# A change to a kernel

A Trainium2 kernel in raw Bass. Each change is traced through the code before it is run; then its result is given, and at the end why.

## The inputs

From the reference program:

~~~python
D_MODEL = 2048
BATCH = 1
SEQ = 256
DEPTH = 2
N_EVEN = (DEPTH + 1) // 2
N_ODD = DEPTH // 2
D_FF = 4 * D_MODEL
HEAD_DIM = 128
ROT_DIM = HEAD_DIM // 4
ROPE_THETA = 500000.0
D_RNN = D_MODEL // 2
RNN_BLOCKS = 16
RNN_BLOCK_W = D_RNN // RNN_BLOCKS
CONV_W = 4
RG_C = 8.0
H_DIL = (D_MODEL - D_RNN) // HEAD_DIM
D_DIL = H_DIL * HEAD_DIM
DIL_PATTERNS = ((128, 1), (512, 4), (2048, 16))
H_DIFF = D_MODEL // (2 * HEAD_DIM)
D_DIFF = H_DIFF * 2 * HEAD_DIM
EVEN_IN = 2 * D_RNN + 3 * D_DIL
ODD_IN = 3 * D_DIFF
BLK = 128
ALPHA = (2 * DEPTH) ** 0.25
BETA = (8 * DEPTH) ** -0.25
LN_EPS = 1e-5
RMS_EPS = 1e-5
NEG = -1e30
kernel_name = 'hybrid_rglru_dilated_diffattn_trunk'
_drawn_inputs = setup_inputs
def setup_inputs(seed: int = 0) -> dict:
    key = jax.random.key(seed)
    ks = jax.random.split(key, 24)
    f32 = jnp.float32
    def nrm(k, shape, scale):
        return jax.random.normal(k, shape, f32) * scale
    u = jax.random.uniform(ks[9], (N_EVEN, D_RNN), f32, 0.9, 0.999)
    sg = u ** (1.0 / RG_C)
    rg_lambda = jnp.log(sg) - jnp.log1p(-sg)
    return {
        'x': nrm(ks[0], (BATCH, SEQ, D_MODEL), 1.0),
        'positions': jnp.broadcast_to(jnp.arange(SEQ, dtype=jnp.int32), (BATCH, SEQ)),
        'ev_w_in': nrm(ks[1], (N_EVEN, D_MODEL, EVEN_IN), D_MODEL ** -0.5),
        'ev_conv_w': nrm(ks[2], (N_EVEN, CONV_W, D_RNN), CONV_W ** -0.5),
        'ev_conv_b': nrm(ks[3], (N_EVEN, D_RNN), 0.01),
        'ev_gate_a_w': nrm(ks[4], (N_EVEN, RNN_BLOCKS, RNN_BLOCK_W, RNN_BLOCK_W), RNN_BLOCK_W ** -0.5),
        'ev_gate_a_b': nrm(ks[5], (N_EVEN, D_RNN), 0.01),
        'ev_gate_x_w': nrm(ks[6], (N_EVEN, RNN_BLOCKS, RNN_BLOCK_W, RNN_BLOCK_W), RNN_BLOCK_W ** -0.5),
        'ev_gate_x_b': nrm(ks[7], (N_EVEN, D_RNN), 0.01),
        'ev_rg_lambda': rg_lambda,
        'ev_w_out': nrm(ks[8], (N_EVEN, D_RNN + D_DIL, D_MODEL), (D_RNN + D_DIL) ** -0.5 * BETA),
        'od_w_in': nrm(ks[10], (N_ODD, D_MODEL, ODD_IN), D_MODEL ** -0.5),
        'od_lambda_q1': nrm(ks[11], (N_ODD, HEAD_DIM), 0.1),
        'od_lambda_k1': nrm(ks[12], (N_ODD, HEAD_DIM), 0.1),
        'od_lambda_q2': nrm(ks[13], (N_ODD, HEAD_DIM), 0.1),
        'od_lambda_k2': nrm(ks[14], (N_ODD, HEAD_DIM), 0.1),
        'od_subln_g': 1.0 + nrm(ks[15], (N_ODD, 2 * HEAD_DIM), 0.02),
        'od_w_out': nrm(ks[16], (N_ODD, D_DIFF, D_MODEL), D_DIFF ** -0.5 * BETA),
        'ln_mix_g': 1.0 + nrm(ks[17], (DEPTH, D_MODEL), 0.02),
        'ln_mix_b': nrm(ks[18], (DEPTH, D_MODEL), 0.01),
        'ln_mlp_g': 1.0 + nrm(ks[19], (DEPTH, D_MODEL), 0.02),
        'ln_mlp_b': nrm(ks[20], (DEPTH, D_MODEL), 0.01),
        'mlp_w1': nrm(ks[21], (DEPTH, D_MODEL, D_FF), D_MODEL ** -0.5),
        'mlp_w2': nrm(ks[22], (DEPTH, D_FF, D_MODEL), D_FF ** -0.5 * BETA),
    }
def setup_inputs(seed=0):
    import zlib
    import numpy as np
    out = dict(_drawn_inputs(seed))
    spreads = {}
    factors = {'ev_conv_b': 8.0,
     'ev_gate_a_b': 64.0,
     'ev_gate_x_b': 64.0,
     'od_lambda_q1': 3.934,
     'od_lambda_q2': 64.0,
     'od_lambda_k2': 64.0,
     'od_subln_g': 27.005,
     'ln_mix_b': 3.41,
     'ln_mlp_b': 3.488}
    for name, (base, spread) in spreads.items():
        noise = np.random.default_rng([zlib.crc32(name.encode()), seed]).standard_normal(out[name].shape)
        drawn = base * np.exp(spread * noise) if base else spread * noise
        out[name] = __import__('jax').numpy.asarray(drawn.astype(out[name].dtype))
    for name, factor in factors.items():
        out[name] = (out[name] * factor).astype(out[name].dtype)
    return out
~~~

## The kernel

This version passes the check below. Parts that the changes do not touch are left out, as marked.

~~~python
from contextlib import ExitStack
import numpy as np
import concourse.bass as bass
from concourse import mybir
F32 = mybir.dt.float32
F32R = mybir.dt.float32r
I32 = mybir.dt.int32
ALU = mybir.AluOpType
ACT = mybir.ActivationFunctionType
AX = mybir.AxisListType
P = 128
S = 256
TOK = S // P
D = 2048
# ... lines 15 to 30 left out
CN = 512
# ... lines 32 to 43 left out
FB = D_FF // CN
GROUPS = D // CN
X_AT = (0, 8, 20, 32)
HALF_BANKS, FULL_BANKS = (4, 5, 0, 1, 6, 7, 4, 5), (0, 1, 6, 7)
N_NDVE = (0, 6, 12)
# ... lines 49 to 54 left out
PAIRED = FB // 2
# ... lines 56 to 61 left out
DOWN = PAIR_CHUNKS // 2
# ... lines 63 to 99 left out
N_OOUT = N_M0 + 4 * PAIRED - 1
N_M1 = N_OOUT + 3
def out_order(early, late):
    o = [(nb, kp, kp == early[0], False) for nb in range(3) for kp in early]
    o += [(nb, kp, False, kp == late[-1]) for nb in range(3) for kp in late]
# ... lines 105 to 116 left out
LN_PIECES = ((0, 256), (256, 1024), (1024, D))
# ... lines 118 to 140 left out
def build(nc, x, positions, ev_w_in, ev_conv_w, ev_conv_b, ev_gate_a_w, ev_gate_a_b, ev_gate_x_w,
# ... lines 142 to 150 left out
    with ExitStack() as ctx:
# ... lines 152 to 155 left out
        ps = ctx.enter_context(nc.psum_tensor("ps", [P, 8, 512], F32))
        xT = sb("xT", [P, KT, 2, S], F32R)
        yT = sb("yT", [P, KT, 2, S], F32R)
        res = sb("res", [P, TOK, D])
# ... lines 160 to 169 left out
        vs = sb("vs", [P, TOK, CN])
# ... lines 171 to 177 left out
        stats = sb("stats", [P, TOK, 4, 6])
        mv = sb("mv", [P, TOK, 2])
# ... lines 180 to 186 left out
        head_o = late[:, 6 * P:6 * P + TOK * S].rearrange("p (t n) -> p t n", t=TOK)
        ln_x = ks[:].rearrange("p a s -> p (a s)").rearrange("p (b n) -> p b n", b=2)
        gain_ps, bias_ps = (ps[:, 2 * n:2 * n + 2].rearrange("p b n -> p (b n)") for n in range(2))
        ln_half = ks[:].rearrange("p a s -> p (a s)").rearrange("p (b n) -> p b n", b=4)
# ... lines 191 to 193 left out
        turned_in = [b[:].rearrange("p a s -> p (a s)").rearrange("p (c t f i) -> p c t f i", c=NQ, t=TOK, i=QUAD)
                     for b in (cross, qs)]
        tiles_moved = ks[:].rearrange("p a s -> p (a s)").rearrange("p (t a f i) -> p t a f i", t=TOK, a=NQ, i=QUAD)
# ... lines 197 to 202 left out
        x_whole = [late[:, 0:n * CK * S].rearrange("p (e k t s) -> p e k t s", e=n, k=CK, t=TOK) for n in (N_FIRST, N_LATER)]
# ... lines 204 to 206 left out
        prod_2_4, prod_1_3 = (b[:].rearrange("p a s -> p (a s)").rearrange("p (t n) -> p t n", t=TOK) for b in (qs, ks))
# ... lines 208 to 233 left out
        s_nact, s_ndve = sem("normalised_by_scalar"), sem("normalised_by_vector")
        s_tr, s_lnx, s_xhi, s_xlo = (sem("x_tiles_turned"), sem("ln_applied"), sem("x_hi_made"),
# ... lines 236 to 286 left out
        def ln_cols(n, kt):
            at = 64 * (n % 2) + 16 * (n // 2) + kt
            return lnT[:, at:at + 1], lnT[:, at + 32:at + 33]
        @block.sync
        def _(sp):
# ... lines 292 to 305 left out
            def load_out(order, blk, w):
                for n, (nb, kp, _, _) in enumerate(order[::2]):
                    load(blk + n // PAIRS, n % PAIRS, w[kp // 2, nb])
            def mlp(layer, b0):
                def move_hidden(buf, first, last):
                    for n in range(first, last):
                        a, c = divmod(n, NQ)
# ... lines 313 to 317 left out
                def up_unit(blk, u, pairs, p):
                    q = u % PAIRS
                    load_used(blk + u // PAIRS, q, 2 * q + 1 if 0 <= u - PAIRS in SUMMED and pairs > 1 else 2 * q + 2,
                              w_pair[layer][KT_PAIR[u], pairs:PAIRED][p])
# ... lines 322 to 364 left out
                with sp.Fori(0, PAIRED - 3) as i:
                    pair_step(i)
                pair_step(PAIRED - 3)
                for v in range(2 * PAIRS):
                    if v < PAIRS:
                        down_unit(b0 + 2 * FB - 2, PAIRED - 1, v, summed=False)
                    else:
                        load(b0 + 2 * FB - 1, v % PAIRS, w_m2[layer][PAIRED * 2 - 2 + v % 2, v // 2])
# ... lines 373 to 397 left out
        def _(pool):
# ... lines 399 to 424 left out
            for n, (tok, a, b) in enumerate(FIN_POOL):
# ... lines 426 to 429 left out
                nc.gpsimd.tensor_tensor(cols, cols, gain_bias[:, 1, a:b], ALU.add).then_inc(s_fin_pool, 1)
        @block.scalar
        def _(act):
# ... lines 433 to 465 left out
            def copy_v(blk, bank):
                act.wait_ge(s_used, (blk + 1) * BLK)
                nc.scalar.activation(vs[:], ps[:, bank:bank + 2], ACT.Copy).then_inc(s_v, 1)
            def x_hi(n, j, until=0):
                m = X_AT[n] + (j if n == 0 else 4 + j)
                bank = 4 + j % 4 if n == 0 else FULL_BANKS[j - 4]
                act.wait_ge(s_tr, m + 1)
                if n == 0:
                    nc.scalar.activation(xT[:, 2 * j:2 * j + 2, 0], ps[:, bank].rearrange("p (a s) -> p a s", a=2),
                                         ACT.Copy).then_inc(s_xhi, 1)
                    return
                if j >= 6:
                    act.wait_ge(s_xlo, m - 1)
                else:
                    act.wait_ge(s_xlo, X_AT[n] + 2 * j - 2)
                if until:
                    act.wait_ge(s_used, until)
                for i in range(2):
                    g, b = ln_cols(n - 1, 2 * j + i)
                    ins = nc.scalar.activation(ln_x[:, j % 2, i * S:(i + 1) * S], ps[:, bank, i * S:(i + 1) * S],
                                               ACT.Identity, scale=g, bias=b)
                ins.then_inc(s_lnx, 1)
                act.wait_ge(s_lnx, m - 7)
                nc.scalar.activation(xT[:, 2 * j:2 * j + 2, 0], ln_x[:, j % 2].rearrange("p (a s) -> p a s", a=2),
# ... lines 490 to 504 stand in the diff
            def first_lead():
                for j in range(2):
                    x_hi(0, j)
                    split_hi(B_EIN, j)
                for j in range(2, 8):
                    split_hi(B_EIN, j)
                    x_hi(0, j)
                split_hi(B_EIN, 8)
                split_hi(B_EIN, 9)
            def root(n, tok):
                act.wait_ge(s_var, 2 * n + tok + 1)
                nc.scalar.activation(std[:, tok:tok + 1], mv[:, tok, 1:2], ACT.Sqrt, bias=eps).then_inc(s_std, 1)
# ... lines 517 to 525 stand in the diff
                lead_hi(blk, 6, 0)
                half_hi(n + 1, 6)
                half_hi(n + 1, 7)
                x_hi(n + 1, 4, until=blk * BLK + 1)
                lead_hi(blk, 7, 0)
                x_hi(n + 1, 5, until=blk * BLK + 1)
                x_hi(n + 1, 6, until=blk * BLK + 2)
                split_hi(blk, 8)
                x_hi(n + 1, 7, until=blk * BLK + 2)
                split_hi(blk, 9)
            def last_layer_norm():
                def normalise(tok):
                    act.wait_ge(s_shift, tok + 1)
                    for row, a, b in FIN_POOL:
                        if row == tok:
                            nc.scalar.activation(res[:, tok, a:b], res[:, tok, a:b], ACT.Identity,
                                                 scale=rstd[:, tok:tok + 1], bias=shift[:, tok:tok + 1]).then_inc(s_nact, 1)
                act.wait_ge(s_gb, 128)
                act.wait_ge(s_block_tr, 2 * FB)
                nc.scalar.activation(gain_ps, gain_bias[:, 0, 0:2 * CN], ACT.Copy).then_inc(s_gb_ps, 1)
                nc.scalar.activation(bias_ps, gain_bias[:, 1, 0:2 * CN], ACT.Copy).then_inc(s_gb_ps, 1)
                root(3, 0)
                normalise(0)
                act.wait_ge(s_bn, 31)
                nc.scalar.activation(ps[:, 4], gain_bias[:, 0, 2 * CN:3 * CN], ACT.Copy).then_inc(s_gb_ps, 1)
# ... lines 551 to 553 left out
            def exps(idx, views):
                act.wait_ge(s_neg, idx + 1)
                for view, a, b in views:
                    ins = nc.scalar.activation(view, view, ACT.Exp, bias=neg_max[:, a, b:b + 1],
# ... lines 558 to 562 left out
            def even_start(c):
                if c == 12:
                    act.wait_ge(s_ang, 1)
                    nc.scalar.activation(rope[0:ROT, 0], ang, ACT.Sin, scale=0.5)
                    nc.scalar.activation(rope[0:ROT, 1], ang, ACT.Sin).then_inc(s_sin, 1)
                if c == 18:
                    act.wait_ge(s_abs, 1)
                    nc.scalar.activation(sp_k[:, 1], sp_k[:, 0], ACT.Exp, scale=-1.0).then_inc(s_eabs, 1)
# ... lines 571 to 579 left out
            def first_tap(g):
                act.wait_ge(s_turned, 2 * (5 + 2 * g))
                for f in range(4):
                    ft = 4 * g + f
                    ins = nc.scalar.activation(x_conv[:, f], x_rnn[:, f], ACT.Identity,
                                               scale=evT[:, 24 + ft:25 + ft], bias=evT[:, 32 + ft:33 + ft])
                ins.then_inc(s_tap, 1)
            def sigmoids(g, r):
                act.wait_ge(s_gate, 2 * g + r + 1)
                for f in (2 * r, 2 * r + 1):
                    ft, bank = 4 * g + f, 6 + f % 2
                    nc.scalar.activation(gate_r[:, f], ps[:, bank, 0:S], ACT.Sigmoid, bias=evT[:, 40 + ft:41 + ft])
                    ins = nc.scalar.activation(gate_i[:, f], ps[:, bank, S:2 * S], ACT.Sigmoid,
                                               bias=evT[:, 48 + ft:49 + ft])
                ins.then_inc(s_sig, 1)
            def decay_tanh(g):
                act.wait_ge(s_k8, 1)
                act.wait_ge(s_sig, 2 * g + 2)
                for f in range(4):
                    col = 4 * g + f
                    nc.scalar.activation(rnn_t[:, f], gate_r[:, f], ACT.Tanh, scale=sp_k[:, 2, col:col + 1]).then_inc(s_tanh, 1)
            def decay_exp(g):
                act.wait_ge(s_tanh, 8 * g + 4)
                for f in range(4):
                    col = 4 * g + f
                    nc.scalar.activation(gate_r[:, f], gate_r[:, f], ACT.Exp, scale=sp_k[:, 3, col:col + 1]).then_inc(s_tanh, 1)
# ... lines 606 to 614 left out
            def even_events(c):
                for s0, h0 in SLOTS:
                    s, r = divmod(c - s0 - 3, 3)
# ... lines 618 to 652 left out
            def mlp(n, b0):
# ... lines 654 to 703 left out
                def pair_step(i, last=False):
                    blk = i * PAIR_BLOCKS + (b0 + 2 + PAIR_BLOCKS)
                    turn = i + layer * (PAIRED - 2)
# ... lines 707 to 736 left out
                with act.Fori(0, PAIRED - 3) as i:
                    pair_step(i)
                pair_step(PAIRED - 3, last=True)
# ... lines 740 to 752 left out
            def squares(idx, bank):
                act.wait_ge(s_O, idx + 1)
                for q in range(2):
                    ins = nc.scalar.activation(head_o[:, q], ps[:, bank, q * S:(q + 1) * S], ACT.Square,
                                               scale=1.0 / 16.0, accum_out=ms[:, q:q + 1])
                ins.then_inc(s_ms, 1)
                act.wait_ge(s_ms, idx - 7)
                nc.scalar.activation(ms_std, ms, ACT.Sqrt, bias=eps).then_inc(s_msr, 1)
# ... lines 761 to 806 left out
        def _(pe):
# ... lines 808 to 829 left out
            def natural_chunk(blk, k, pair, src, kt, start, stop):
                pe.wait_ge(s_lo, blk * BLK + (k + 1))
                for tok in range(TOK):
                    toks, bank = slice(tok * P, tok * P + P), ps[:, pair[tok]]
                    for i in range(CK):
                        hi, lo = w_hi[:, k % NSPL, i], w_lo[:, k % NSPL, i]
                        nc.tensor.matmul(bank, src[:, kt + i, 0, toks], hi, start=(start and i == 0), stop=False)
                        nc.tensor.matmul(bank, src[:, kt + i, 0, toks], lo, start=False, stop=False)
                        ins = nc.tensor.matmul(bank, src[:, kt + i, 1, toks], hi, start=False,
                                               stop=(stop and i == CK - 1))
                ins.then_inc(s_used, 1)
            def natural_end(blk, src, steps):
                for tok in range(TOK):
                    toks = slice(tok * P, tok * P + P)
                    for k, (bank, kt, start, stop) in enumerate(steps, BLK - len(steps)):
                        if tok == 0:
                            pe.wait_ge(s_lo, blk * BLK + (k + 1))
                        for i in range(CK):
                            hi, lo = w_hi[:, k % NSPL, i], w_lo[:, k % NSPL, i]
                            out = ps[:, bank + tok]
                            nc.tensor.matmul(out, src[:, kt + i, 0, toks], hi, start=(start and i == 0), stop=False)
                            nc.tensor.matmul(out, src[:, kt + i, 0, toks], lo, start=False, stop=False)
                            ins = nc.tensor.matmul(out, src[:, kt + i, 1, toks], hi, start=False,
                                                   stop=(stop and i == CK - 1))
                        if tok == 1:
                            ins.then_inc(s_used, 1)
                        elif stop:
                            ins.then_inc(s_tok0, 1)
            def turn_x(n, j):
                piece = 1 if j < 1 else 2 if j < 4 else 3
                if n == 0:
                    pe.wait_ge(s_x[j], 16)
                    if j >= 4:
                        pe.wait_ge(s_xlo, j - 3)
                else:
                    pe.wait_ge(s_ndve, N_NDVE[n - 1] + 3 + piece)
                    pe.wait_ge(s_xlo, X_AT[n] + j - 1)
                bank = 4 + j % 4 if n == 0 else FULL_BANKS[j - 4]
                for i in range(2):
                    for tok in range(TOK):
                        at = (2 * j + i) * P
                        ins = nc.tensor.transpose(ps[:, bank, i * S + tok * P:i * S + tok * P + P],
                                                  res[:, tok, at:at + P], ident)
                ins.then_inc(s_tr, 1)
            def turn_half(n, m):
                tok, j = divmod(m, 4)
                pe.wait_ge(s_ndve, N_NDVE[n - 1] + 3 * tok + (1 if j < 1 else 2))
                if m >= 6:
                    pe.wait_ge(s_xlo, X_AT[n] + m - 5)
                for i in range(2):
                    at = (2 * j + i) * P
                    ins = nc.tensor.transpose(ps[:, HALF_BANKS[m], i * P:i * P + P], res[:, tok, at:at + P], ident)
                ins.then_inc(s_tr, 1)
            def three_products(out, act, hi, lo, start, stop):
                nc.tensor.matmul(out, act[0], hi, start=start, stop=False)
                nc.tensor.matmul(out, act[0], lo, start=False, stop=False)
                return nc.tensor.matmul(out, act[1], hi, start=False, stop=stop)
            def end_and_lead(n, last, steps):
                blk = last + 1
                def end_products(tok, k, i):
                    kt, start, stop = steps[k - 4]
                    act = [yT[:, kt + i, h, tok * P:tok * P + P] for h in range(2)]
                    return three_products(ps[:, 6 + tok], act, w_hi[:, k % NSPL, i], w_lo[:, k % NSPL, i],
                                          start and i == 0, stop and i == CK - 1)
                def lead_products(tok, k, i):
                    if i == 0 and tok == 0:
                        pe.wait_ge(s_lo, last * BLK + LEAD_POS[k])
                    if i == 0:
                        pe.wait_ge(s_xlo, X_AT[n] + 4 * tok + k + 1)
                    act = [xT[:, CK * k + i, h, tok * P:tok * P + P] for h in range(2)]
                    hi, lo = (spare_part(blk, k, part)[:, i * CN:i * CN + CN] for part in range(2))
                    ins = three_products(ps[:, 2 + tok], act, hi, lo, k == 0 and i == 0, False)
                    if tok == 1 and i == CK - 1:
                        ins.then_inc(s_used, 1)
                for k in range(4, BLK):
                    pe.wait_ge(s_lo, last * BLK + END_POS[k - 4])
                    for i in range(CK):
                        ins = end_products(0, k, i)
                ins.then_inc(s_tok0, 1)
                pe.wait_ge(s_added, (N_EOUT + 3, N_OOUT, N_OOUT + 3)[n - 1])
                for k in range(4, BLK):
                    end_products(1, k, 0)
                    if k == 6:
                        turn_half(n, 0)
                    end_products(1, k, 1).then_inc(s_used, 1)
                    if k == 6:
                        turn_half(n, 1)
                turn_half(n, 2)
                lead_products(0, 0, 0)
                lead_products(0, 0, 1)
                turn_half(n, 3)
                lead_products(0, 1, 0)
                lead_products(0, 1, 1)
                lead_products(0, 2, 0)
                turn_half(n, 4)
                lead_products(0, 2, 1)
                turn_half(n, 5)
                lead_products(0, 3, 0)
                lead_products(0, 3, 1)
                lead_products(1, 0, 0)
# ... lines 930 to 943 stand in the diff
                    if k < 6:
                        turn_x(n, k + 2)
            def keep_busy(count):
                for _ in range(count):
                    nc.tensor.matmul(ps[:, 0, 0:P], ident, ident, start=True, stop=True)
            def first_chunk():
                pe.wait_ge(s_xlo, 1)
                pe.wait_ge(s_hi, 1)
                for i in range(CK):
                    both = xT[:, i].rearrange("p h s -> p (h s)")
                    for f in range(4):
                        nc.tensor.matmul(ps[:, f], w_hi[:, 0, i, f * P:f * P + P], both, start=i == 0, stop=False)
                pe.wait_ge(s_lo, 1)
                for i in range(CK):
                    for f in range(4):
                        ins = nc.tensor.matmul(ps[:, f, S:2 * S], w_lo[:, 0, i, f * P:f * P + P], xT[:, i, 0],
                                               start=False, stop=False)
                ins.then_inc(s_used, 1)
            def lead():
                keep_busy(3)
                turn_x(0, 0)
                keep_busy(5)
                turn_x(0, 1)
                first_chunk()
                for k in range(BLK):
                    if k > 0:
                        pe.wait_ge(s_xlo, k + 1)
                        turned_chunk(B_EIN, k, 0)
                    if k + 2 < 8:
                        turn_x(0, k + 2)
# ... lines 974 to 1012 left out
            def even_events(c):
                for s0, h0 in SLOTS:
                    s, r = divmod(c - s0, 3)
# ... lines 1016 to 1028 left out
            for c in range(BLK, B_EOUT * BLK):
                b, k = divmod(c, BLK)
# ... lines 1031 to 1041 left out
            for n, (nb, kp, first, last) in enumerate(EVEN_OUT):
# ... lines 1043 to 1045 left out
                if first and nb == 1:
                    pe.wait_ge(s_turned, 2 * T_OIN)
                if kp == 0 and nb == 0:
                    pe.wait_ge(s_yalo, 1)
                if kp == 2 and nb == 0:
                    pe.wait_ge(s_yalo, 2)
                if first and nb == 3:
                    pe.wait_ge(s_sig, 4)
                if n < len(EVEN_OUT) - 4:
                    natural_chunk(B_EOUT, n, EVEN_PAIRS[nb], yT, CK * kp, first, last)
                    even_events(B_EOUT * BLK + n)
            end_and_lead(1, B_M0 - 1, [(CK * o[1], False, o[3]) for o in EVEN_OUT[-4:]])
            def mlp(n, b0, n0):
# ... lines 1059 to 1061 left out
                def wide_chunk(blk, k, cell, kt, starts, stop):
                    pe.wait_ge(s_lo, blk * BLK + (k + 1))
                    for tok in range(TOK):
# ... lines 1065 to 1086 left out
                def down(blk, k, pair, w, src=hT):
                    nb, quarter = divmod(k, 4)
                    pe.wait_ge(s_lo, blk * BLK + (k + 1))
                    for tok in range(TOK):
# ... lines 1091 to 1107 left out
                for k in range(2 * BLK):
                    if k in (8, 12):
                        pe.wait_ge(s_added, n0 + k // 4 - 1)
                    down(blk + 2, k, ((4, 5), (6, 7))[k // 4 % 2], in_place(FIRST_CELL[DOWN + k], k))
                def pair_step(i):
                    blk = i * PAIR_BLOCKS + (b0 + 2 + PAIR_BLOCKS)
                    turn = i + layer * (PAIRED - 2)
                    pe.wait_ge(s_block_tr, i * 2 + (h0 + 4))
                    for u, kind in enumerate(UNITS):
                        if kind == "S":
                            first, last = u == SUMMED[0], u == SUMMED[-1]
                            if first:
                                pe.wait_ge(s_sum_lo, 2 * layer + 2)
                                pe.wait_ge(s_added, i * 4 + (n0 + 3))
                            plain_products(blk, u, turn, first, last)
                            if first:
                                pe.wait_ge(s_added, i * 4 + (n0 + 4))
# ... lines 1125 to 1130 left out
                    for k in range(2 * BLK):
# ... lines 1132 to 1136 left out
                        if k in (8, 12):
                            pe.wait_ge(s_added, i * 4 + (n0 + 3 + k // 4))
                        down(blk + 2, k, ((4, 5), (6, 7))[k // 4 % 2], in_place(RING_CELL[DOWN + k], k))
                with pe.Fori(0, PAIRED - 3) as i:
                    pair_step(i)
                pair_step(PAIRED - 3)
                blk = b0 + 2 * FB - 2
                for k in range(2 * BLK - 4):
                    if k in (0, 2):
                        pe.wait_ge(s_hlo, h0 + FB - 1 + k // 2)
                    if k % 4 == 0:
                        pe.wait_ge(s_added, n0 + 4 * (PAIRED - 1) + k // 4 - 1)
                    down(blk, k, ((4, 5), (6, 7))[k // 4 % 2], [(w_hi[:, k % NSPL, i], w_lo[:, k % NSPL, i]) for i in range(CK)], hT_last)
                pe.wait_ge(s_added, n0 + 4 * (PAIRED - 1) + 2)
# ... lines 1151 to 1175 left out
            def turn_head(idx, bank):
                pe.wait_ge(s_on, idx - 7)
                for e in range(2):
                    for tok in range(TOK):
# ... lines 1180 to 1199 left out
            def odd_group(g, later=0):
                for k in range(3 * BLK):
                    j, kk = divmod(k, BLK)
# ... lines 1203 to 1218 left out
            for n, (nb, kp, first, last) in enumerate(ODD_OUT):
# ... lines 1220 to 1222 left out
                if first and nb == 2:
                    pe.wait_ge(s_v, 2 + GROUPS)
                if kp == 6 and nb == 0:
                    pe.wait_ge(s_ylo, H_DIL + H_DIFF)
                if n < len(ODD_OUT) - 4:
                    natural_chunk(B_OOUT, n, ODD_PAIRS[nb], yT, CK * kp, first, last)
# ... lines 1229 to 1232 left out
        def _(dve):
# ... lines 1234 to 1238 left out
            def spare_lo(last, k):
                dve.wait_ge(s_hi, last * BLK + LEAD_POS[k])
                nc.vector.tensor_tensor(spare_part(last + 1, k, 1), flat(raw[:, k]), spare_part(last + 1, k, 0).bitcast(F32),
                                        ALU.subtract).then_inc(s_lo, 1)
            def last_block_lo(last):
                spare_lo(last, 0)
                split_lo(last, 6, END_POS[2])
                spare_lo(last, 1)
                split_lo(last, 7, END_POS[3])
                spare_lo(last, 2)
                spare_lo(last, 3)
            def add_cross(t, dst):
                for h in range(2):
                    dve.wait_ge(s_cross, t * 2 + (h + 1))
                    nc.vector.tensor_tensor(dst[:, 2 * h:2 * h + 2], ps[:, 2 * h:2 * h + 2, 0:S],
                                            cross[:, 2 * h:2 * h + 2], ALU.add).then_inc(s_turned, 1)
            def rotate(t, dst):
                dve.wait_ge(s_sin, 1)
                dve.wait_ge(s_turned, t * 2 + 2)
                swapped, part = cross[0:ROT], dst[0:ROT]
                cos, sin = (rope[0:ROT, n:n + 1].to_broadcast([ROT, 4, S]) for n in range(2))
                own.step(nc.vector.stream_shuffle(flat(swapped), flat(part), [(p + ROT // 2) % ROT for p in range(ROT)]))
                own.settle(dve)
                own.step(nc.vector.tensor_tensor(swapped, swapped, sin, ALU.mult))
                own.step(nc.vector.tensor_tensor(part, part, cos, ALU.mult))
            def rotated(dst):
                own.settle(dve)
                nc.vector.tensor_tensor(dst[0:ROT], dst[0:ROT], cross[0:ROT], ALU.add).then_inc(s_roped, 1)
            def x_lo(n, j):
                hi = xT[:, 2 * j:2 * j + 2, 0].bitcast(F32)
                dve.wait_ge(s_xhi, X_AT[n] + (j if n == 0 else 4 + j) + 1)
                src = (ps[:, 4 + j % 4] if n == 0 else ln_x[:, j % 2]).rearrange("p (a s) -> p a s", a=2)
                nc.vector.tensor_tensor(xT[:, 2 * j:2 * j + 2, 1], src, hi, ALU.subtract).then_inc(s_xlo, 1)
            def first_lead():
                for j in range(2):
                    x_lo(0, j)
                    split_lo(B_EIN, j)
                for j in range(2, 8):
                    split_lo(B_EIN, j)
# ... lines 1278 to 1283 stand in the diff
                dve.wait_ge(s_xhi, X_AT[n] + m + 1)
                nc.vector.tensor_tensor(lo, ln_half[:, m % 4].rearrange("p (a s) -> p a s", a=2), hi.bitcast(F32),
                                        ALU.subtract).then_inc(s_xlo, 1)
            def scale_input(half):
                cols = res[:, half]
                dve.wait_ge(s_tr, 8)
                nc.vector.tensor_scalar(cols, cols, ALPHA, None, ALU.mult).then_inc(s_scaled, 1)
            def gain_residual(n, nb):
                cols = res[:, :, nb * CN:nb * CN + CN]
                gain, bias = (gain_bias[:, i:i + 1, nb * CN:nb * CN + CN].to_broadcast([P, TOK, CN]) for i in range(2))
                dve.wait_ge(s_gb, 32 * (n + 1))
                dve.wait_ge(s_tr, X_AT[n + 1] + 2 * nb + 6)
                own.step(nc.vector.scalar_tensor_tensor(out=cols, in0=cols, scalar=ALPHA, in1=gain, op0=ALU.mult,
                                                        op1=ALU.mult))
                own.settle(dve)
                nc.vector.scalar_tensor_tensor(out=cols, in0=bias, scalar=ALPHA, in1=cols, op0=ALU.mult,
                                               op1=ALU.add).then_inc(s_gained, 1)
            def add_natural(n, nb, pair, until):
# ... lines 1302 to 1310 stand in the diff
                own.step(nc.vector.tensor_tensor(cols, ps[:, (4, 6)[nb % 2] + tok], cols, ALU.add))
                own.settle(dve)
                nc.vector.bn_stats(stats[:, tok, nb], cols).then_inc(s_bn, 1)
                dve.wait_ge(s_bn, n_bn)
            def moments(n, tok):
                nc.vector.bn_aggr(mv[:, tok], stats[:, tok].rearrange("p a b -> p (a b)")).then_inc(s_var, 1)
                dve.wait_ge(s_std, 2 * n + tok + 1)
                own.step(nc.vector.reciprocal(rstd[:, tok:tok + 1], std[:, tok:tok + 1]))
                own.settle(dve)
            def minus_mean(tok):
                nc.vector.tensor_scalar(shift[:, tok:tok + 1], rstd[:, tok:tok + 1], mv[:, tok, 0:1], -1.0,
                                        ALU.mult, ALU.mult).then_inc(s_shift, 1)
            def norm_piece(tok, a, b):
# ... lines 1324 to 1355 stand in the diff
                x_lo(n + 1, 4)
                split_lo(blk, 7)
                x_lo(n + 1, 5)
                x_lo(n + 1, 6)
                split_lo(blk, 8)
                x_lo(n + 1, 7)
                split_lo(blk, 9)
            def final_columns(n):
                tok, a, b = FIN_DVE[n]
                if b <= 2 * CN:
                    return tok, res[:, tok, a:b], gain_ps[:, a:b], bias_ps[:, a:b]
                return tok, res[:, tok, a:b], ps[:, 4, a - 2 * CN:b - 2 * CN], ps[:, 6, a - 2 * CN:b - 2 * CN]
            def final_gain(n):
                tok, cols, gain, _ = final_columns(n)
                own.step(nc.vector.scalar_tensor_tensor(out=cols, in0=cols, scalar=mv[:, tok, 0:1], in1=gain,
                                                        op0=ALU.subtract, op1=ALU.mult))
            def final_bias(n):
                tok, cols, _, bias = final_columns(n)
                own.settle(dve)
                nc.vector.scalar_tensor_tensor(out=cols, in0=cols, scalar=rstd[:, tok:tok + 1], in1=bias,
                                               op0=ALU.mult, op1=ALU.add).then_inc(s_fin_dve, 1)
            def last_layer_norm():
                dve.wait_ge(s_tok0, 4)
                add_end(0, 3, 31)
                moments(3, 0)
# ... lines 1381 to 1385 left out
                add_end(1, 3, 32)
# ... lines 1387 to 1402 left out
            def rope_turns():
                own.settle(dve)
                big = 1.5 * 2.0 ** 23
                own.step(nc.vector.tensor_scalar(turns, ang, float(1 / (2 * np.pi)), big, ALU.mult, ALU.add))
# ... lines 1407 to 1415 left out
                for part in two_pi:
                    own.step(nc.vector.scalar_tensor_tensor(out=ang, in0=turns, scalar=-part, in1=ang, op0=ALU.mult,
                                                            op1=ALU.add))
# ... lines 1419 to 1421 left out
            def rope_tables():
# ... lines 1423 to 1426 left out
                own.step(nc.vector.tensor_scalar(rope[0:ROT, 0], rope[0:ROT, 0], -2.0, 1.0, ALU.mult, ALU.add))
# ... lines 1428 to 1435 left out
            def softplus(part):
                e, s2, p, lam = sp_k[:, 1], sp_k[:, 2], sp_k[:, 3], evT[:, 56:64]
                if part == 0:
                    dve.wait_ge(s_eabs, 1)
                    own.step(nc.vector.tensor_scalar(s2, e, 2.0, None, ALU.add))
# ... lines 1441 to 1448 left out
                if part == 1:
                    for d in (13, 11, 9, 7, 5, 3):
                        own.settle(dve)
                        own.step(nc.vector.scalar_tensor_tensor(out=p, in0=p, scalar=1.0 / d, in1=s2, op0=ALU.add,
                                                                op1=ALU.mult))
                if part == 2:
                    own.settle(dve)
                    own.step(nc.vector.scalar_tensor_tensor(out=p, in0=p, scalar=1.0, in1=e, op0=ALU.add, op1=ALU.mult))
                    own.step(nc.vector.tensor_scalar(s2, lam, -1.0, 0.0, ALU.mult, ALU.max))
                    own.settle(dve)
                    own.step(nc.vector.scalar_tensor_tensor(out=p, in0=p, scalar=2.0, in1=s2, op0=ALU.mult, op1=ALU.add))
# ... lines 1460 to 1463 left out
            def lambda_dots():
                dve.wait_ge(s_lam, 80)
                for n in range(2):
                    nc.vector.tensor_tensor_reduce(lam_vec[:, 2 * n, 0:HD], lam_vec[:, 2 * n, 0:HD],
                                                   lam_vec[:, 2 * n + 1, 0:HD], 1.0, 0.0, ALU.mult, ALU.add,
                                                   dots[:, n:n + 1]).then_inc(s_dot, 1)
                own.step(nc.vector.tensor_scalar(sub_g[:], sub_g[:], 1.0 - LAMBDA_INIT, None, ALU.mult))
            def minus_lambda():
# ... lines 1472 to 1474 left out
                own.step(nc.vector.tensor_scalar(neg_lam, neg_lam, -LAMBDA_INIT, None, ALU.add))
# ... lines 1476 to 1493 left out
            def even_softmax(h):
                p = h % 2
                dve.wait_ge(s_S, h + 1)
                own.step(nc.vector.scalar_tensor_tensor(out=sm[:, p], in0=ps[:, 6, 0:3 * P], scalar=SCALE,
                                                        in1=cst[:, K_EVEN:K_EVEN + 3 * P], op0=ALU.mult, op1=ALU.add))
# ... lines 1499 to 1513 left out
            def conv(g, back):
# ... lines 1515 to 1518 left out
                for f in range(4):
                    col = (3 - back) * FT_RNN + 4 * g + f
                    ins = nc.vector.scalar_tensor_tensor(
                        out=x_conv[:, f, back:S], in0=x_rnn[:, f, 0:S - back], scalar=evT[:, col:col + 1],
                        in1=x_conv[:, f, back:S], op0=ALU.mult, op1=ALU.add)
# ... lines 1524 to 1534 left out
            def scale_squared(g):
                own.settle(dve)
                nc.vector.scalar_tensor_tensor(out=flat(rnn_t), in0=flat(x_conv), scalar=1.0, in1=flat(rnn_t),
                                               op0=ALU.add, op1=ALU.mult).then_inc(s_frac, 1)
# ... lines 1539 to 1541 left out
            def recurrence(g, half):
# ... lines 1543 to 1545 left out
                for f in (2 * half, 2 * half + 1):
                    own.step(nc.vector.tensor_tensor_scan(x_conv[:, f], gate_r[:, f], gate_i[:, f], 0.0, ALU.mult, ALU.add))
# ... lines 1548 to 1555 left out
            def even_events(c):
                for s0, h0 in SLOTS:
                    s, r = divmod(c - s0 - 3, 3)
# ... lines 1559 to 1596 left out
            def out_events(n, order, pairs, n0, base):
                if n == 23:
                    if n0 == N_EOUT:
                        dve.wait_ge(s_scaled, TOK)
                    else:
                        dve.wait_ge(s_gained, 2 * GROUPS)
                for m, (nb, kp, _, last) in enumerate(order):
                    if last and nb < 3 and n == m + 4:
                        add_natural(n0 + nb, nb, pairs[nb], base + m + 1)
                        bn(nb, n0 + nb + 1)
# ... lines 1607 to 1613 left out
            def mlp(n, b0, n0):
# ... lines 1615 to 1661 left out
                def add_down(blk, q, nb, k):
                    add_natural(q * 4 + (n0 + nb), nb, ((4, 5), (6, 7))[nb % 2], blk * BLK + k)
                def sums_of_x(part, batch):
                    a11, a21, a12, a22 = (x_whole[batch][:, :, k, t] for k in range(CK) for t in range(TOK))
                    if part == 0:
                        dve.wait_ge(s_xlo, X_AT[n + 1] + 12)
# ... lines 1668 to 1670 left out
                        own.step(nc.vector.tensor_tensor(late[:, 0:kts * S].rearrange("p (k s) -> p k s", s=S), hi, lo,
                                                         ALU.add))
# ... lines 1673 to 1675 left out
                    kind, a, b, op = ((S_A21_A22, a21, a22, ALU.add), (S_A21_LESS_A11, a21, a11, ALU.subtract),
# ... lines 1677 to 1692 left out
                for k in range(PAIR_CHUNKS):
# ... lines 1694 to 1717 left out
                    if k in (DOWN + 8, DOWN + 12):
                        nb = (k - DOWN - 8) // 4
                        dve.wait_ge(s_gained, n * GROUPS + nb + 1)
                        add_down(blk, 0, nb, DOWN + 4 * nb + 4)
# ... lines 1722 to 1724 left out
                def join_products(turn, part):
# ... lines 1726 to 1732 left out
                    nc.vector.tensor_tensor(out, a, b, ALU.add).then_inc(s_prod, 1)
                def complete(bank, joined):
                    nc.vector.tensor_tensor(ps[:, bank:bank + 2], ps[:, bank:bank + 2], joined, ALU.add).then_inc(s_final, 1)
                def pair_step(i, last=False):
                    blk = i * PAIR_BLOCKS + (b0 + 2 + PAIR_BLOCKS)
                    turn = i + layer * (PAIRED - 2)
# ... lines 1739 to 1797 left out
                    for k in range(DOWN + 6, PAIR_CHUNKS):
                        lo(k)
                        if k in (DOWN + 7, DOWN + 11):
                            nb = (k - DOWN - 7) // 4
                            add_down(blk, i + 1, nb, DOWN + 4 * nb + 4)
                    if last:
                        hidden_lo(b + 2, 0, hT_last)
                with dve.Fori(0, PAIRED - 3) as i:
                    pair_step(i)
                pair_step(PAIRED - 3, last=True)
                blk, last = b0 + 2 * FB - 2, b0 + 2 * FB - 1
                for k in range(2 * BLK if last + 1 == B_END else 2 * BLK - 2):
                    last_lo(blk, k)
                    if k == 1:
                        squared(FB - 2, 1)
                        add_down(blk, PAIRED - 2, 2, -4)
                    if k == 2:
                        hidden_lo(FB - 2, 1, hT_last)
                    if k == 3:
                        add_down(blk, PAIRED - 2, 3, 0)
                    if k in (8, 12, 15):
                        add_down(blk, PAIRED - 1, k // 4 - 2 + k // 15, (4, 8, 12)[k // 4 - 2 + k // 15])
                    if k in (9, 13):
                        bn(k // 4 - 2, n0 + 4 * (PAIRED - 1) + k // 4 - 1)
                if last + 1 < B_END:
                    spare_lo(last, 0)
                    split_lo(last, 6, END_POS[2])
# ... lines 1825 to 1833 stand in the diff
                    last_layer_norm()
            mlp(0, B_M0, N_M0)
            def odd_softmax(idx):
                dve.wait_ge(s_P, idx)
                dve.wait_ge(s_S, idx + 1)
                mask = cst[:, K_ODD:K_ODD + 3 * P].rearrange("p (a n) -> p a n", a=1).to_broadcast([P, 2, 3 * P])
                own.step(nc.vector.scalar_tensor_tensor(out=sm[:], in0=ps[:, 6:8, 0:3 * P], scalar=SCALE, in1=mask,
                                                        op0=ALU.mult, op1=ALU.add))
                own.settle(dve)
                nc.vector.tensor_reduce(neg_max[:, 0], sm[:, :, 0:P], AX.X, ALU.max, negate=True)
                nc.vector.tensor_reduce(neg_max[:, 1], sm[:, :, P:3 * P], AX.X, ALU.max, negate=True).then_inc(s_neg, 1)
            def odd_probs(idx, hh):
                dve.wait_ge(s_exp, idx + 1)
                own.step(nc.vector.reciprocal(r_sums.rearrange("p a b -> p (a b)"), sums.rearrange("p a b -> p (a b)")))
                own.settle(dve)
                own.step(nc.vector.tensor_scalar(r_sums[:, :, 1], r_sums[:, :, 1], neg_lam, None, ALU.mult))
                own.settle(dve)
                for q, cols in ((0, slice(0, P)), (1, slice(P, 3 * P))):
                    own.step(nc.vector.tensor_scalar(sm[:, 1, cols], sm[:, 1, cols], r_sums[:, q, 1:2], None, ALU.mult))
                own.settle(dve)
                for q, cols in ((0, slice(0, P)), (1, slice(P, 3 * P))):
                    ins = nc.vector.scalar_tensor_tensor(out=probs[:, hh, cols], in0=sm[:, 0, cols],
                                                         scalar=r_sums[:, q, 0:1], in1=sm[:, 1, cols],
                                                         op0=ALU.mult, op1=ALU.add)
                ins.then_inc(s_P, 1)
# ... lines 1859 to 1916 left out
            for k in range(2, 30):
                split_lo(B_OOUT, k)
                odd_events(k, 14, 12)
                out_events(k, ODD_OUT, ODD_PAIRS, N_OOUT, B_OOUT * BLK)
# ... lines 1921 to 1938 left out
~~~

## The check

Each version is built for the chip and then run in the instruction-level simulator with its race detector on. The run must end, and the outputs must be finite and agree with the reference within bounds. A version can fail by a data race, a semaphore race, a deadlock, NaN or inf, wrong values, a read of memory that it has not written, or a refusal by the build. The simulator fills memory that was never written with NaN and refuses most reads of bytes that still belong to an earlier tile. The race detector takes semaphore waits and drains, with what follows from them, as order. Queue order serves between TensorE's matmuls and transposes, except in the row-tile case below; on another engine it does not order a compute instruction's write after an earlier compute instruction's read, whatever the distance. It also counts as data races, when nothing orders them, two engines on one PSUM bank and 32-partition quadrant, reads included; two matmuls from different row tiles of one tiling mode into one bank and quadrant; and two Pool instructions in which different Q7 cores both read or both write the same 16 partitions, the cores being counted from each operand's start partition. A wait on an engine's compute instruction covers its earlier compute instructions. Most reads of SBUF or PSUM bytes last written under another tensor's name are refused, padding included.

## Change 1, to the kernel above

~~~diff
--- before.py
+++ after.py
@@ -490,15 +490,6 @@
                                      ACT.Copy).then_inc(s_xhi, 1)
             def half_hi(n, m):
                 tok, j = divmod(m, 4)
-                bank = HALF_BANKS[m]
-                act.wait_ge(s_tr, X_AT[n] + m + 1)
-                if m >= 4:
-                    act.wait_ge(s_xlo, X_AT[n] + m - 3)
-                for i in range(2):
-                    g, b = ln_cols(n - 1, 2 * j + i)
-                    ins = nc.scalar.activation(ln_half[:, m % 4, i * P:i * P + P], ps[:, bank, i * P:i * P + P],
-                                               ACT.Identity, scale=g, bias=b)
-                ins.then_inc(s_lnx, 1)
                 act.wait_ge(s_lnx, X_AT[n] + m - 7)
                 nc.scalar.activation(xT[:, 2 * j:2 * j + 2, 0, tok * P:tok * P + P],
                                      ln_half[:, m % 4].rearrange("p (a s) -> p a s", a=2), ACT.Copy).then_inc(s_xhi, 1)
@@ -517,9 +508,10 @@
             def norm_and_lead(n, blk):
                 root(n, 0)
                 lead_hi(blk, 4, 0)
-                for m in range(4):
+                for m in range(3):
                     half_hi(n + 1, m)
                 root(n, 1)
+                half_hi(n + 1, 3)
                 lead_hi(blk, 5, 0)
                 half_hi(n + 1, 4)
                 half_hi(n + 1, 5)
@@ -930,14 +922,14 @@
                 lead_products(1, 0, 1)
                 turn_half(n, 6)
                 lead_products(1, 1, 0)
+                turn_half(n, 7)
                 lead_products(1, 1, 1)
-                turn_half(n, 7)
+                turn_x(n, 4)
                 lead_products(1, 2, 0)
                 lead_products(1, 2, 1)
-                turn_x(n, 4)
+                turn_x(n, 5)
                 lead_products(1, 3, 0)
                 lead_products(1, 3, 1)
-                turn_x(n, 5)
                 for k in range(4, BLK):
                     pe.wait_ge(s_xlo, X_AT[n] + k + 5)
                     natural_chunk(blk, k, (2, 3), xT, CK * k, False, k == BLK - 1)
@@ -1278,6 +1270,14 @@
                     x_lo(0, j)
                 split_lo(B_EIN, 8)
                 split_lo(B_EIN, 9)
+            def half_x(n, m):
+                tok, j = divmod(m, 4)
+                dve.wait_ge(s_tr, X_AT[n] + m + 1)
+                for i in range(2):
+                    g, b = ln_cols(n - 1, 2 * j + i)
+                    ins = nc.vector.tensor_scalar(ln_half[:, m % 4, i * P:i * P + P], ps[:, HALF_BANKS[m], i * P:i * P + P],
+                                                  g, b, ALU.mult, ALU.add)
+                ins.then_inc(s_lnx, 1)
             def half_lo(n, m):
                 tok, j = divmod(m, 4)
                 hi, lo = (xT[:, 2 * j:2 * j + 2, h, tok * P:tok * P + P] for h in range(2))
@@ -1302,9 +1302,9 @@
                 dve.wait_ge(s_used, until)
                 nc.vector.tensor_tensor(res[:, :, nb * CN:nb * CN + CN], ps[:, pair[0]:pair[0] + 2],
                                         res[:, :, nb * CN:nb * CN + CN], ALU.add).then_inc(s_added, 1)
-            def bn(nb, n):
+            def bn(nb, n, toks=range(TOK)):
                 dve.wait_ge(s_added, n)
-                for tok in range(TOK):
+                for tok in toks:
                     nc.vector.bn_stats(stats[:, tok, nb], res[:, tok, nb * CN:nb * CN + CN]).then_inc(s_bn, 1)
             def add_end(tok, nb, n_bn):
                 cols = res[:, tok, nb * CN:nb * CN + CN]
@@ -1324,32 +1324,49 @@
                 nc.vector.tensor_scalar(res[:, tok, a:b], res[:, tok, a:b], mv[:, tok, 0:1], rstd[:, tok:tok + 1],
                                         ALU.subtract, ALU.mult).then_inc(s_ndve, 1)
             def norm_and_lead(n, blk):
+                split_late = n == 1
                 dve.wait_ge(s_tok0, n + 1)
-                add_end(0, 3, 8 * n + 7)
+                add_end(0, 3, 8 * n + (6 if split_late else 7))
                 moments(n, 0)
-                for a, b in LN_PIECES:
-                    norm_piece(0, a, b)
+                norm_piece(0, *LN_PIECES[0])
+                norm_piece(0, *LN_PIECES[1])
+                if not split_late:
+                    norm_piece(0, *LN_PIECES[2])
+                half_x(n + 1, 0)
+                half_x(n + 1, 1)
                 half_lo(n + 1, 0)
+                if split_late:
+                    bn(2, N_OOUT, (1,))
+                half_lo(n + 1, 1)
                 dve.wait_ge(s_used, blk * BLK)
                 cols = res[:, 1, 3 * CN:4 * CN]
                 own.step(nc.vector.tensor_tensor(cols, ps[:, 7], cols, ALU.add))
-                half_lo(n + 1, 1)
+                half_x(n + 1, 2)
                 own.settle(dve)
                 nc.vector.bn_stats(stats[:, 1, 3], cols).then_inc(s_bn, 1)
                 half_lo(n + 1, 2)
                 dve.wait_ge(s_bn, 8 * n + 8)
                 nc.vector.bn_aggr(mv[:, 1], stats[:, 1].rearrange("p a b -> p (a b)")).then_inc(s_var, 1)
-                half_lo(n + 1, 3)
+                half_x(n + 1, 3)
                 dve.wait_ge(s_std, 2 * n + 2)
                 own.step(nc.vector.reciprocal(rstd[:, 1:2], std[:, 1:2]))
                 own.settle(dve)
                 norm_piece(1, *LN_PIECES[0])
+                if split_late:
+                    spare_lo(blk - 1, 3)
+                half_lo(n + 1, 3)
                 norm_piece(1, *LN_PIECES[1])
+                half_x(n + 1, 4)
                 split_lo(blk, 4)
                 half_lo(n + 1, 4)
+                half_x(n + 1, 5)
+                if split_late:
+                    norm_piece(0, *LN_PIECES[2])
                 norm_piece(1, *LN_PIECES[2])
                 half_lo(n + 1, 5)
                 split_lo(blk, 5)
+                half_x(n + 1, 6)
+                half_x(n + 1, 7)
                 half_lo(n + 1, 6)
                 half_lo(n + 1, 7)
                 split_lo(blk, 6)
@@ -1825,9 +1842,8 @@
                     spare_lo(last, 1)
                     add_down(blk, PAIRED - 1, 2, 12)
                     split_lo(last, 7, END_POS[3])
+                    bn(2, n0 + 4 * (PAIRED - 1) + 3, (0,))
                     spare_lo(last, 2)
-                    bn(2, n0 + 4 * (PAIRED - 1) + 3)
-                    spare_lo(last, 3)
                     norm_and_lead(n + 1, last + 1)
                 else:
                     bn(2, n0 + 4 * (PAIRED - 1) + 3)
~~~

### Trace

1. Hunks, in the diff's order.
 - ACT `half_hi`: loses its `s_tr` wait, its `s_xlo` wait and the two Identity activations into `ln_half[:, m % 4]`; keeps the `s_lnx` wait and the copy to `xT`.
 - ACT `norm_and_lead`: `half_hi(n + 1, 3)` moves behind `root(n, 1)`.
 - PE `end_and_lead`: `turn_half(n, 7)`, `turn_x(n, 4)` and `turn_x(n, 5)` move earlier.
 - DVE: new `half_x`, reading `ps[:, HALF_BANKS[m]]`, writing `ln_half`, incrementing `s_lnx`.
 - DVE `bn`: gains `toks`.
 - DVE `norm_and_lead`: `split_late = n == 1`; for it `bn(2)` of token 1, `spare_lo(..., 3)` and `norm_piece(0, *LN_PIECES[2])` come later; `half_x` calls are interleaved.
 - DVE `mlp` end: `bn(2, ..., (0,))` replaces both tokens, and `spare_lo(last, 3)` leaves.

2. `half_x` operands. `tensor_scalar` takes one PSUM tensor input and two `[P, 1]` SBUF scalars, and writes SBUF. The Trainium skill's PSUM page allows VectorE one tensor input from PSUM, with pointer scalars not counted. It is legal. The code that fills `lnT` is left out, so that order is not judged.

3. `s_lnx` now has two incrementing engines. Can one wait be met by different increments? For n=1 (`X_AT` 8), half m waits for 8+m-7 = m+1, so values 1 to 8 come from DVE. `x_hi` j=4 to 7 has m = 16 to 19 and waits for 9 to 12, from ACT. ACT reaches `x_hi(4)` only after `half_hi(7)` has waited for 8. DVE's next increment, 13, comes in the next layer norm, after `x_lo(7)` waited on `s_xhi`. The counts are ordered; no semaphore race here.

4. Reuse of `ln_half`: does `half_x(4)` overwrite slot 0 before its readers finish? ACT's reader `half_hi(0)` increments `s_xhi`, which `half_lo(0)` waits for. The DVE reader `half_lo(0)` precedes `own.step(...reciprocal(rstd[:, 1:2]...))` and `own.settle(dve)`, and a settled instruction covers earlier ones. Slots 1 and 2 close the same way, as `half_lo(1)` and `half_lo(2)` both stand before that settle. Slot 3: `half_lo(3)` comes after it, but `half_lo(4)` waits for `half_hi(4)`, which waits for `half_x(4)`, a later DVE instruction than `half_lo(3)`. `half_x(7)` follows. The removed ACT wait is not missed.

5. PSUM banks, `HALF_BANKS` = 4,5,0,1,6,7,4,5. `turn_half(6)` rewrites bank 4 after `s_xlo` ≥ `X_AT`+1, hence after `half_lo(0)` and the read by `half_x(0)`. `turn_half(7)` waits for +2, covering bank 5. `turn_x(4)` goes to bank 0 and waits for +3, after `half_x(2)`; `turn_x(5)` goes to bank 1 and waits for +4, after `half_x(3)`. Those reads are covered.

6. `bn` counts at n=1. Before the layer norm: 8, plus two each for nb 0 and 1, plus one, is 13. `add_end(0, 3, ...)` makes 14, equal to 8+6. `bn(2, N_OOUT, (1,))` makes 15 and the last statistics 16, equal to 8n+8. `N_OOUT` = `N_M0` + 4·`PAIRED` - 1 equals n0 + 4(`PAIRED`-1) + 3. These agree.

7. Progress for n=0 on DVE, where `split_late` is false. `s_ndve` from base 0: piece (0,0) gives 1, (0,1) 2, (0,2) 3, (1,0) 4, (1,1) 5, (1,2) 6. PE's `turn_half` waits for `N_NDVE[n - 1] + 3 * tok + (1 if j < 1 else 2)`: m=0 for 1, m=1 to 3 for 2, m=4 for 4, m=5 to 7 for 5. `half_x(4)` and `half_x(5)` stand behind piece (1,1), value 5, so `turn_half(4)` and `turn_half(5)` can be issued. Before them PE passes `lead_products(0, 2, 0)`, needing `s_xlo` +3 from `half_lo(2)`, already issued. `turn_half(7)` now follows `lead_products(1, 1, 0)`, which needs +6, from `half_lo(5)`; that precedes `half_x(6)` and `half_x(7)`. No cycle at n=0.

8. The same at n=1, reached through `norm_and_lead(n + 1, last + 1)` from `mlp(0, B_M0, N_M0)`. The PE side has argument 2, so the base is `N_NDVE[1]` = 6. The new DVE order of pieces is (0,0) = 7, (0,1) = 8, (1,0) = 9, (1,1) = 10, then (0,2) = 11, then (1,2) = 12. Do PE's thresholds still match? m=0 waits for 7, m=1 to 3 for 8: met. m=4 (tok 1, j 0) waits for 6+3+1 = 10: met by (1,1), ahead of `half_x(n + 1, 4)`. m=5 (tok 1, j 1) waits for 6+3+2 = 11.

9. Who gives 11? The printed DVE order after (1,1) is `half_x(4)`, `split_lo(blk, 4)`, `half_lo(4)`, `half_x(n + 1, 5)`, and only then `norm_piece(0, *LN_PIECES[2])`. `half_x(5)` first does `dve.wait_ge(s_tr, X_AT[n] + m + 1)` = 20+6 = 26. The 26th `s_tr` increment is `turn_half(2, 5)`: the earlier ones are 20 before this layer norm and `turn_half` 0 to 4. PE is held in `turn_half(2, 5)` at `s_ndve` 11, and DVE is held in `half_x(5)` in front of the instruction that gives 11.

10. Could another increment release it? `norm_piece` is the printed incrementer of `s_ndve`, and `N_NDVE` = (0, 6, 12) leaves exactly six per layer norm, all accounted for by the pieces. `s_tr` cannot rise otherwise, since the transposes are on the same PE queue behind the blocked one. The cycle closes on every schedule.

11. Weighing. The new `ln_half` writes and PSUM reads are covered where the lines are printed, and n=0 runs through. The postponed third piece of token 0 shifts the `s_ndve` numbering that `turn_half` still uses, so PE and DVE should wait on each other for ever at the second layer norm. A stop without progress is the forecast.

Verdict before the run: it deadlocks (chance of passing: 3 in 100).

### Result

The version deadlocked.

~~~text
DeadlockException: Deadlock detected!
simulate(): machine quiescent with 22 timeline(s) still parked — deadlock:
  core 0 I-1207: parked on SemWait { wait: SyncWait { sync_type: semaphore, id: 153, ant_name: Some("residual_gained"), wait_mode: sem_ge_imm, wait_value: Some(8), wait_reg: None }, receive_overhead_ns: 8 }
  core 0 I-12311: parked on SemWait { wait: SyncWait { sync_type: semaphore, id: 148, ant_name: Some("x_tiles_turned"), wait_mode: sem_ge_imm, wait_value: Some(26), wait_reg: None }, receive_overhead_ns: 7 }
  core 0 I-2375: parked on SemWait { wait: SyncWait { sync_type: semaphore, id: 149, ant_name: Some("ln_applied"), wait_mode: sem_ge_imm, wait_value: Some(18), wait_reg: None }, receive_overhead_ns: 8 }
[cut]
~~~

## Trying a fix

Steps 8 to 10 found this fault. `x_tiles_turned` at 26 is `half_x(2, 5)`; `ln_applied` at 18 is `half_hi(2, 5)`, 20 + 5 - 7. The repair makes `turn_half(2, ...)` count two earlier pieces, not three, so token 1 needs 9 and 10, keeping the postponed piece.

~~~diff
--- before.py
+++ after.py
@@ -866,5 +866,5 @@
             def turn_half(n, m):
                 tok, j = divmod(m, 4)
-                pe.wait_ge(s_ndve, N_NDVE[n - 1] + 3 * tok + (1 if j < 1 else 2))
+                pe.wait_ge(s_ndve, N_NDVE[n - 1] + (2 if n == 2 else 3) * tok + (1 if j < 1 else 2))
                 if m >= 6:
                     pe.wait_ge(s_xlo, X_AT[n] + m - 5)
~~~

Piece (1,0) gives 9 and piece (1,1) gives 10, both ahead of `half_x(5)`, and bank 7 was read before the settle in front of them. `turn_x` still waits for 12, which includes both last pieces. `half_lo(5)` then frees `lead_products(1, 1, 0)`. The other layer norms keep their values. The risk left is a race or count in unprinted lines, such as the filling of `lnT` or the loads behind `spare_lo`. Chance of passing: 88 in 100.

The patched version passed the check.

The run confirms that the renumbered wait ends the deadlock and that the forecast's risk in unprinted lines, `lnT` and the loads behind `spare_lo`, did not show; the patched version was not run on a chip. The patch cures the fault and gives up nothing of the change. Another place to mend, traced but not run, is the Vector queue, with the postponed piece moved just ahead of `half_x(n + 1, 5)`, at the cost of postponing it less.

## Why change 1 failed

The deciding rule, from the code, is that a counting wait's threshold, read in the order in which the increments are made, must cover the work that the waiter needs and must be reached without an increment that itself depends on the waiter. In the kernel before the change all three pieces of token 0 came first, so a stride of 3 per token named exactly the pieces of token 1 that the transposes read.

A chip would hang too: the Trainium skill's page on debugging hangs names unsatisfiable semaphore waits as a cause.

The trace in hindsight. The forecast was right, and by the real cause; steps 8 and 9 decided it. Step 2 left the filling of `lnT` unjudged, and step 4 leaned on `own.settle`, whose definition is left out. The patched version keeps `half_x` and its `ln_half` order and passed, so the race detector found no race there. Step 7's view that n=0 runs through is borne out by the same run. Step 10's count of six per layer norm rested on `N_NDVE` and the printed pieces.

To carry over. When a change reorders instructions that increment one counting semaphore, renumber the increments in the new order and check each waiter's threshold against them, for every layer whose order differs.
